# A change to a kernel

A Trainium2 kernel in Tile. Each change is traced through the code before it is run; then its result is given, and at the end why.

## The inputs

From the reference program:

~~~python
D_MODEL = 1024
BATCH = 1
SEQ = 512
DEPTH = 1
DA_HEADS = 4
DA_QK_DIM = 64
DA_V_DIM = 2 * DA_QK_DIM
SB_HEADS = 8
SB_DIM = 64
DIL_PAIRS = ((128, 1), (512, 4), (2048, 16))
DIL_GROUPS = len(DIL_PAIRS)
DIL_HEADS_PER_GROUP = 4
DIL_HEADS = DIL_GROUPS * DIL_HEADS_PER_GROUP
DIL_DIM = 128
N_BRANCHES = 3
Q_BLOCK = 128
D_FF = 4 * D_MODEL
PLE_DIM = 256
REL_BUCKETS = 32
REL_MAX_DIST = 2048
BIAS_HEADS = DA_HEADS + DIL_HEADS
DEEPNORM_ALPHA = (2 * DEPTH) ** 0.25
DEEPNORM_BETA = (8 * DEPTH) ** -0.25
LN_EPS = 1e-5
RMS_EPS = 1e-5
IN_SIZES = (
    DA_HEADS * 2 * DA_QK_DIM, DA_HEADS * 2 * DA_QK_DIM, DA_HEADS * DA_V_DIM,
    SB_HEADS * SB_DIM, SB_HEADS * SB_DIM, SB_HEADS * SB_DIM,
    DIL_HEADS * DIL_DIM, DIL_HEADS * DIL_DIM, DIL_HEADS * DIL_DIM,
    N_BRANCHES * D_MODEL,
)
VALUE_SLOTS = (2, 5, 8)
IN_COLS = sum(IN_SIZES)
DA_OUT = DA_HEADS * DA_V_DIM
SB_OUT = SB_HEADS * SB_DIM
DIL_OUT = DIL_HEADS_PER_GROUP * DIL_DIM
def setup_inputs(seed: int = 0) -> dict:
    key = jax.random.key(seed)
    ks = jax.random.split(key, 20)
    f32 = jnp.float32
    nrm = lambda k, shape, s: jax.random.normal(k, shape, f32) * s
    col_scale = jnp.concatenate([jnp.full((s,), DEEPNORM_BETA if idx in VALUE_SLOTS else 1.0, f32)
                                 for idx, s in enumerate(IN_SIZES)])
    return {
        "x": nrm(ks[0], (BATCH, SEQ, D_MODEL), 1.0),
        "p": nrm(ks[1], (DEPTH, BATCH, SEQ, PLE_DIM), 1.0),
        "w_in": nrm(ks[2], (DEPTH, D_MODEL, IN_COLS), D_MODEL ** -0.5) * col_scale,
        "da_lambda": nrm(ks[3], (DEPTH, 4, DA_QK_DIM), 0.1),
        "da_norm": 1.0 + nrm(ks[4], (DEPTH, DA_V_DIM), 0.02),
        "w_branch_da": nrm(ks[5], (DEPTH, DA_OUT, D_MODEL), DA_OUT ** -0.5),
        "w_branch_sb": nrm(ks[6], (DEPTH, SB_OUT, D_MODEL), SB_OUT ** -0.5),
        "w_branch_dil": nrm(ks[7], (DEPTH, DIL_OUT, D_MODEL), DIL_OUT ** -0.5),
        "w_out": nrm(ks[8], (DEPTH, D_MODEL, D_MODEL), D_MODEL ** -0.5 * DEEPNORM_BETA),
        "ln1_g": 1.0 + nrm(ks[9], (DEPTH, D_MODEL), 0.02),
        "ln1_b": nrm(ks[10], (DEPTH, D_MODEL), 0.02),
        "w_up": nrm(ks[11], (DEPTH, D_MODEL, D_FF), D_MODEL ** -0.5),
        "w_down": nrm(ks[12], (DEPTH, D_FF, D_MODEL), D_FF ** -0.5 * DEEPNORM_BETA),
        "w_ple_gate": nrm(ks[13], (DEPTH, D_MODEL, D_MODEL), D_MODEL ** -0.5),
        "w_ple": nrm(ks[14], (DEPTH, PLE_DIM, D_MODEL), PLE_DIM ** -0.5 * DEEPNORM_BETA),
        "ln2_g": 1.0 + nrm(ks[15], (DEPTH, D_MODEL), 0.02),
        "ln2_b": nrm(ks[16], (DEPTH, D_MODEL), 0.02),
        "rel_bias": nrm(ks[17], (REL_BUCKETS, BIAS_HEADS), 0.3),
    }
def setup_inputs(seed=0):
    import zlib
    import numpy as np
    out = dict(_drawn_inputs(seed))
    spreads = {}
    factors = {'da_lambda': 8.0,
     'da_norm': 22.946,
     'ln1_g': 2.783,
     'ln1_b': 2.817,
     'ln2_g': 8.232,
     'ln2_b': 8.189,
     'w_branch_dil': 3.966}
    for name, (base, spread) in spreads.items():
        noise = np.random.default_rng([zlib.crc32(name.encode()), seed]).standard_normal(out[name].shape)
        drawn = base * np.exp(spread * noise) if base else spread * noise
        out[name] = __import__('jax').numpy.asarray(drawn.astype(out[name].dtype))
    for name, factor in factors.items():
        out[name] = (out[name] * factor).astype(out[name].dtype)
    return out
~~~

## The kernel

This version passes the check below. Parts that the changes do not touch are left out, as marked.

~~~python
import math
from collections import deque
from contextlib import ExitStack
import numpy as np
import concourse.bass as bass
from concourse import mybir
from concourse.masks import make_identity
F32 = mybir.dt.float32
F32R = mybir.dt.float32r
BF16 = mybir.dt.bfloat16
AF = mybir.ActivationFunctionType
OP = mybir.AluOpType
S = 512
D = 1024
P = 128
FF = 4096
ALPHA = 2.0 ** 0.25
EPS = 1e-5
LAM_INIT = 0.8 - 0.6 * math.exp(0.0)
NEG = -1.0e30
REL_BUCKETS = 32
REL_MAX_DIST = 2048
OFF = {}
# ... lines 24 to 45 left out
def trunk(tc, a, out):
    nc = tc.nc
    es = ExitStack()
    with es:
        big = es.enter_context(tc.tile_pool(name="big", bufs=64))
        ring = es.enter_context(tc.tile_pool(name="ring", bufs=1))
        one = es.enter_context(tc.tile_pool(name="one", bufs=1))
        psum = es.enter_context(tc.tile_pool(name="psum", bufs=1, space=bass.MemoryType.PSUM))
        dram = es.enter_context(tc.tile_pool(name="dram", bufs=1, space=bass.MemoryType.DRAM))
        nc.scalar.preload_act_table_set("natural_log_exp_and_others")
        NSLOT = 43
        uid = [0]
        def nm(s):
            uid[0] += 1
            return f"{s}_{uid[0]}"
        def slot(name, dt=F32):
            return big.tile([P, 512], dt, name=nm(name), tag="s", bufs=NSLOT)
        def small(name, n):
            return one.tile([P, n], F32, name=nm(name), tag=f"sm{n}", bufs=12)
        def mm_bank():
            return psum.tile([P, 512], F32, name=nm("mm"), tag="mm", bufs=2)
        def at_bank():
            return psum.tile([P, 512], F32, name=nm("at"), tag="at", bufs=6)
        def mm3(ps, wh, wl, xh, xl, start, stop):
            nc.tensor.matmul(ps, wh, xh, start=start, stop=False, skip_group_check=True)
            nc.tensor.matmul(ps, wh, xl, start=False, stop=False, skip_group_check=True)
            nc.tensor.matmul(ps, wl, xh, start=False, stop=stop, skip_group_check=True)
        flip = [0]
        def cp(o, i):
            flip[0] ^= 1
            if flip[0]:
                nc.scalar.copy(o, i)
            else:
                nc.vector.tensor_copy(o, i)
        def split_psum(ps, name, scale=1.0):
            h = slot(name + "h", F32R)
            lo = slot(name + "l", F32R)
            nc.scalar.activation(h, ps, AF.Copy, scale=scale)
            nc.vector.scalar_tensor_tensor(lo, ps, scale, h.bitcast(F32), op0=OP.mult, op1=OP.subtract)
            return h, lo
        def sub_hi(o, ps, sc, hi):
            nc.vector.scalar_tensor_tensor(o, ps, sc, hi.bitcast(F32), op0=OP.mult, op1=OP.subtract)
        A, B = slice(0, 64), slice(64, 128)
        def evac_stacked(ps, name, sc):
            ta, tb = slot(name + "a", F32R), slot(name + "b", F32R)
            nc.scalar.activation(ta[A], ps[A], AF.Copy, scale=sc)
            nc.scalar.activation(tb[B], ps[B], AF.Copy, scale=sc)
            sub_hi(ta[B], ps[A], sc, ta[A])
            sub_hi(tb[A], ps[B], sc, tb[B])
            return ta, tb
        def evac_twice(ps, name, sc):
            ta, tb, lo = slot(name + "a", F32R), slot(name + "b", F32R), slot(name + "l", F32R)
            nc.scalar.activation(ta[A], ps[A], AF.Copy, scale=sc)
            nc.scalar.activation(tb[B], ps[B], AF.Copy, scale=sc)
            sub_hi(lo[A], ps[A], sc, ta[A])
            sub_hi(lo[B], ps[B], sc, tb[B])
            nc.vector.tensor_copy(ta[B], ta[A].bitcast(F32))
            nc.vector.tensor_copy(tb[A], tb[B].bitcast(F32))
            return ta, tb, lo
        def mm_pair(ps, st, tw, side, cs, cm, start, stop):
            rs = (A, B)[side]
            nc.tensor.matmul(ps, st[side][:, cs], tw[side][:, cm], start=start, stop=False, skip_group_check=True)
            nc.tensor.matmul(ps, st[side][rs, cs], tw[2][rs, cm], start=False, stop=stop, skip_group_check=True)
        RING, RAW = 8, 3
        chunks = []
        st = {"dma": 0, "split": 0, "freed": 0}
        def chunk(src, w):
            c = {"src": src, "w": w}
            chunks.append(c)
            return c
        def issue_dma():
            c = chunks[st["dma"]]
            r = ring.tile([P, 1024], F32, name=nm("raw"), tag="raw", bufs=RAW)
            c["raw"] = r[:, :c["w"]]
            nc.sync.dma_start(c["raw"], c["src"])
            st["dma"] += 1
        def issue_split():
            c = chunks[st["split"]]
            w = c["w"]
            if c.get("dst") is None:
                h = ring.tile([P, 1024], F32R, name=nm("wh"), tag="wh", bufs=RING)
                lo = ring.tile([P, 1024], F32R, name=nm("wl"), tag="wl", bufs=RING)
                parts = [(h[:, :w], lo[:, :w], 0, w)]
                c["h"], c["l"] = parts[0][:2]
            else:
                parts = c["dst"]
            for h, lo, a0, a1 in parts:
                raw = c["raw"][:, a0:a1]
                nc.scalar.copy(h, raw)
                nc.vector.tensor_sub(lo, raw, h.bitcast(F32))
            st["split"] += 1
        def pump(limit, most=2):
            n = 0
            while n < most and st["split"] < len(chunks) and st["split"] < limit + RING:
                while st["dma"] < len(chunks) and st["dma"] < st["split"] + RAW:
                    issue_dma()
                issue_split()
                n += 1
            while st["dma"] < len(chunks) and st["dma"] < st["split"] + RAW:
                issue_dma()
        items = []
        def item(cs, mm, ev, n=24, need=None):
            items.append({"c": cs, "mm": mm, "ev": ev, "need": need})
        xhT = one.tile([P, 8, 512], F32R, name="xhT", tag="XH", bufs=1)
        xlT = one.tile([P, 8, 512], F32R, name="xlT", tag="XL", bufs=1)
        xh = [xhT[:, k, :] for k in range(8)]
        xl = [xlT[:, k, :] for k in range(8)]
        xt = a["xT"]
        for i in range(4):
            c = chunk(xt[:, 2 * i:2 * i + 2, :].rearrange("p k t -> p (k t)"), 1024)
            c["x"] = i
        T = {}
        V = {}
        gate_raw = {}
        scale = {"da_q": 0.125, "sb_q": 0.125, "dl_q": 128.0 ** -0.5}
        def t_item(nt, name, j):
            c = chunk(a["wt"][nt].rearrange("p k m -> p (k m)"), 1024)
            def mm(ps):
                for k in range(8):
                    s = slice(k * P, k * P + P)
                    mm3(ps, c["h"][:, s], c["l"][:, s], xh[k], xl[k], k == 0, k == 7)
            def ev(ps):
                sc = scale.get(name, 1.0)
                if name in ("sb_k", "da_q"):
                    T[name, j] = evac_stacked(ps, name, sc)
                elif name in ("sb_q", "da_k"):
                    T[name, j] = evac_twice(ps, name, sc)
                elif name == "gate":
                    t = slot("graw")
                    cp(t, ps)
                    gate_raw[j] = t
                else:
                    t = slot(name)
                    if j < 4:
                        o, i = t, ps
                    else:
                        o = t.rearrange("p (c n) -> p c n", c=4)
                        i = ps.rearrange("p (n c) -> p c n", c=4)
                    if name == "dl_q":
                        nc.scalar.activation(o, i, AF.Copy, scale=sc)
                    else:
                        nc.vector.tensor_copy(o, i)
                    T[name, j] = t
            item([c], mm, ev)
        def v_items(nv, name, g):
            cs = [chunk(a["wv"][nv, c].rearrange("p k n -> p (k n)"), 1024) for c in range(4)]
            for tt in range(4):
                def mm(ps, tt=tt):
                    for k in range(8):
                        c = cs[k // 2]
                        s = slice((k % 2) * 512, (k % 2) * 512 + 512)
                        if name == "dl_v" and g > 0:
                            x1, x2 = xh[k][:, tt::4], xl[k][:, tt::4]
                        else:
                            x1, x2 = xh[k][:, tt * P:tt * P + P], xl[k][:, tt * P:tt * P + P]
                        nc.tensor.matmul(ps, x1, c["h"][:, s], start=k == 0, stop=False)
                        nc.tensor.matmul(ps, x1, c["l"][:, s], start=False, stop=False)
                        nc.tensor.matmul(ps, x2, c["h"][:, s], start=False, stop=k == 7)
                def ev(ps, tt=tt):
                    if name == "sb_v":
                        v = [slot(name, F32R).rearrange("p (h two d) -> p h two d", two=2, d=64) for _ in range(2)]
                        pv = ps.rearrange("p (h d) -> p h d", d=64)
                        for i in range(2):
                            hs = slice(4 * i, 4 * i + 4)
                            nc.scalar.copy(v[i][:, :, 0, :], pv[:, hs, :])
                            nc.vector.tensor_sub(v[i][:, :, 1, :], pv[:, hs, :], v[i][:, :, 0, :].bitcast(F32))
# ... lines 212 to 217 left out
        nt = nv = 0
# ... lines 219 to 228 left out
        oT = {}
        oTs = {}
        merged = {}
        sg = {}
        def gate_sig(i, j):
            t = gate_raw.pop(8 * i + j)
            nc.scalar.activation(t, t, AF.Sigmoid)
            sg[i, j] = t
        def branch_items(j):
            c1 = chunk(a["wb1"][j].rearrange("p k m -> p (k m)"), 1024)
            c2 = chunk(a["wb2"][j].rearrange("p k m -> p (k m)"), 512)
            for i in range(3):
                def mm(ps, i=i):
                    c = c2 if i == 2 else c1
                    for k in range(4):
                        s = slice(((i % 2) * 4 + k) * P, ((i % 2) * 4 + k) * P + P)
                        h, lo = oTs[4 * i + k]
                        mm3(ps, c["h"][:, s], c["l"][:, s], h, lo, k == 0, k == 3)
                def ev(ps, i=i):
# ... lines 248 to 254 left out
                    if i == 2:
                        m = merged[j]
                        h = slot("mh", F32R)
                        lo = slot("ml", F32R)
                        nc.scalar.copy(h, m)
                        nc.vector.tensor_sub(lo, m, h.bitcast(F32))
                        merged[j] = (h, lo)
                item([c1, c2] if i == 2 else [], mm, ev, need=[c1, c2])
        first_branch = [None]
        LEAD = 2
        gates = [(j, i) for j in range(8) for i in range(3)]
        for j in range(LEAD):
            for i in range(3):
                t_item(nt, "gate", 8 * i + j)
                nt += 1
        first_branch[0] = len(items)
        for j in range(8):
            branch_items(j)
            if j + LEAD < 8:
                for i in range(3):
                    t_item(nt, "gate", 8 * i + j + LEAD)
                    nt += 1
        x1 = {}
        x1T = {}
        x1Tl = {}
        acc = {}
        lnc = {}
        def ln_consts(g, b):
            for n in (g, b):
                t = [slot(n) for _ in range(2)]
                for h in range(2):
                    src = a[n]
                    nc.gpsimd.dma_start(t[h], bass.AP(tensor=src.tensor, offset=src.offset + 512 * h,
                                                      ap=[[0, P], [1, 512]]))
                lnc[n] = t
        def layer_norm(ts, g, b, fin):
            s6 = one.tile([P, 2, 6], F32, name=nm("bn6"), tag="bn6", bufs=3)
            for h in range(2):
                nc.vector.bn_stats(s6[:, h, :], ts[h])
            mv = small("mv", 2)
            nc.vector.bn_aggr(mv, s6)
            r = small("lr", 2)
            nc.vector.tensor_scalar(r[:, 0:1], mv[:, 1:2], EPS, None, op0=OP.add)
            nc.gpsimd.tensor_tensor(r[:, 0:1], r[:, 0:1], mhalf, OP.pow)
            nc.vector.scalar_tensor_tensor(r[:, 1:2], mv[:, 0:1], -1.0, r[:, 0:1], op0=OP.mult, op1=OP.mult)
            for h in range(2):
                nc.scalar.activation(ts[h], ts[h], AF.Identity, bias=r[:, 1:2], scale=r[:, 0:1])
                nc.vector.tensor_mul(ts[h], ts[h], lnc[g][h])
                nc.vector.tensor_add(ts[h], ts[h], lnc[b][h])
                fin(h, ts[h])
        xn = {}
        def load_xn(tt):
            for h in range(2):
                t = slot("xn")
                nc.gpsimd.dma_start(t, a["xn"][:, tt, 512 * h:512 * h + 512])
                xn[tt, h] = t
        ln1_done = {}
        def wout_items():
            for half in range(2):
                cs = [chunk(a["wo"][half, c].rearrange("p k n -> p (k n)"), 1024) for c in range(4)]
                for tt in range(4):
                    def mm(ps, tt=tt, cs=cs):
                        for k in range(8):
                            c = cs[k // 2]
                            s = slice((k % 2) * 512, (k % 2) * 512 + 512)
                            h, lo = merged[k]
                            q = slice(tt * P, tt * P + P)
                            nc.tensor.matmul(ps, h[:, q], c["h"][:, s], start=k == 0, stop=False)
                            nc.tensor.matmul(ps, h[:, q], c["l"][:, s], start=False, stop=False)
                            nc.tensor.matmul(ps, lo[:, q], c["h"][:, s], start=False, stop=k == 7)
                    def ev(ps, tt=tt, half=half):
                        y = xn.pop((tt, half))
                        nc.vector.scalar_tensor_tensor(y, y, ALPHA, ps, op0=OP.mult, op1=OP.add)
                        x1[tt, half] = y
                        if half:
                            pending.append(ln1_gen(tt))
                    item(cs if tt == 3 else [], mm, ev, need=cs)
        def ln1_gen(tt):
            def fin(h, t):
                pass
            layer_norm([x1[tt, 0], x1[tt, 1]], "ln1_g", "ln1_b", fin)
            yield
            q = slice(tt * P, tt * P + P)
            if not x1T:
                bh = one.tile([P, 8, 512], F32R, name="x1hT", tag="XH", bufs=1)
                bl = one.tile([P, 8, 512], F32R, name="x1lT", tag="XL", bufs=1)
# ... lines 341 to 343 left out
            for h in range(2):
                tp = at_bank()
                for b in range(4):
                    nc.tensor.transpose(tp[:, b * P:b * P + P], x1[tt, h][:, b * P:b * P + P], ident)
                o = x1T["b"][:, 4 * h:4 * h + 4, q]
                t3 = tp.rearrange("p (k t) -> p k t", k=4)
# ... lines 350 to 358 left out
                    def mm(ps, tt=tt, half=half):
                        c = cs[half]
                        for k in range(2):
                            s = slice(k * 512, k * 512 + 512)
                            q = slice(tt * P, tt * P + P)
                            h, lo = pTs[k]
                            nc.tensor.matmul(ps, h[:, q], c["h"][:, s], start=k == 0, stop=False)
                            nc.tensor.matmul(ps, h[:, q], c["l"][:, s], start=False, stop=False)
                            nc.tensor.matmul(ps, lo[:, q], c["h"][:, s], start=False, stop=k == 1)
                    def ev(ps, tt=tt, half=half):
                        t = slot("ple")
                        cp(t, ps)
                        ple[tt, half] = t
                    item([cs[half]] if tt == 3 else [], mm, ev, need=cs)
        def pleg_items():
            for half in range(2):
                cs = [chunk(a["wg"][half, c].rearrange("p k n -> p (k n)"), 1024) for c in range(4)]
                for tt in range(4):
                    def mm(ps, tt=tt, cs=cs):
                        for k in range(8):
                            c = cs[k // 2]
                            s = slice((k % 2) * 512, (k % 2) * 512 + 512)
                            q = slice(tt * P, tt * P + P)
                            nc.tensor.matmul(ps, x1T[k][:, q], c["h"][:, s], start=k == 0, stop=False)
                            nc.tensor.matmul(ps, x1T[k][:, q], c["l"][:, s], start=False, stop=False)
                            nc.tensor.matmul(ps, x1Tl[k][:, q], c["h"][:, s], start=False, stop=k == 7)
                    def ev(ps, tt=tt, half=half):
                        g = slot("sg2")
                        nc.scalar.activation(g, ps, AF.Sigmoid)
                        nc.vector.tensor_mul(g, g, ple.pop((tt, half)))
                        t = x1[tt, half]
                        nc.vector.scalar_tensor_tensor(t, t, ALPHA, g, op0=OP.mult, op1=OP.add)
                        acc[tt, half] = t
                    item(cs if tt == 3 else [], mm, ev, need=cs)
        hid = {}
        NB = 4
        def mlp_items():
            def up(f):
                c = chunk(a["wu"][f].rearrange("p k m -> p (k m)"), 1024)
                def mm(ps):
                    for k in range(8):
                        s = slice(k * P, k * P + P)
                        mm3(ps, c["h"][:, s], c["l"][:, s], x1T[k], x1Tl[k], k == 0, k == 7)
                def ev(ps):
                    t = slot("hid")
                    nc.scalar.activation(t, ps, AF.Relu)
                    nc.vector.tensor_mul(t, t, t)
                    h = slot("hh", F32R)
                    lo = slot("hl", F32R)
                    nc.scalar.copy(h, t)
                    nc.vector.tensor_sub(lo, t, h.bitcast(F32))
                    hid[f] = (h, lo)
                item([c], mm, ev)
            def down(b):
                cs = [chunk(a["wd"][b * NB + f], 1024) for f in range(NB)]
                for tt in range(4):
                    for half in range(2):
                        def mm(ps, tt=tt, half=half):
                            q = slice(tt * P, tt * P + P)
                            s = slice(half * 512, half * 512 + 512)
                            for f in range(NB):
                                h, lo = hid[b * NB + f]
                                c = cs[f]
                                nc.tensor.matmul(ps, h[:, q], c["h"][:, s], start=f == 0, stop=False)
                                nc.tensor.matmul(ps, h[:, q], c["l"][:, s], start=False, stop=False)
                                nc.tensor.matmul(ps, lo[:, q], c["h"][:, s], start=False, stop=f == NB - 1)
                        def ev(ps, tt=tt, half=half):
                            t = acc[tt, half]
                            nc.vector.tensor_add(t, t, ps)
                            if b == FF // P // NB - 1 and half:
                                def fin(h, y):
                                    (nc.sync if h else nc.scalar).dma_start(
                                        out[0, tt * P:tt * P + P, 512 * h:512 * h + 512], y)
                                layer_norm([acc[tt, 0], acc[tt, 1]], "ln2_g", "ln2_b", fin)
                        item(cs if (tt, half) == (3, 1) else [], mm, ev, need=cs)
            nb = FF // P // NB
            for f in range(NB):
                up(f)
            for b in range(nb):
                if b + 1 < nb:
                    for f in range(NB):
                        up((b + 1) * NB + f)
                down(b)
        wout_at = len(items)
        ple_items()
        wout_items()
        pleg_items()
        mlp_items()
        for i in range(4):
            while st["dma"] < min(len(chunks), st["split"] + RAW):
                issue_dma()
            chunks[i]["dst"] = [(xh[2 * i + j], xl[2 * i + j], 512 * j, 512 * j + 512) for j in range(2)]
            issue_split()
        pump(4, 2)
        ident = one.tile([P, P], F32, name="ident")
        make_identity(nc, ident)
        identb = one.tile([P, P], BF16, name="identb")
        nc.vector.tensor_copy(identb, ident)
        mhalf = one.tile([P, 1], F32, name="mhalf")
        nc.vector.memset(mhalf, -0.5)
        ones_f = one.tile([P, P], F32, name="ones_f")
        nc.gpsimd.memset(ones_f, -1.0)
        ones_r = one.tile([P, P], F32R, name="ones_r")
        nc.vector.tensor_copy(ones_r, ones_f)
        tri_f = one.tile([P, P], F32, name="tri_f")
        nc.gpsimd.affine_select(tri_f, ones_f, pattern=[[-1, P]], compare_op=OP.is_ge, fill=0.0,
                                base=0, channel_multiplier=1)
        tri_r = one.tile([P, P], F32R, name="tri_r")
        nc.vector.tensor_copy(tri_r, tri_f)
        mask_f = one.tile([P, 2, P], F32, name="mask_f")
        nc.gpsimd.memset(mask_f, NEG)
        nc.gpsimd.affine_select(mask_f[:, 1, :], mask_f[:, 1, :], pattern=[[-1, P]], compare_op=OP.is_ge,
                                fill=0.0, base=0, channel_multiplier=1)
        mask_b = one.tile([P, 2, P], BF16, name="mask_b")
        nc.vector.tensor_copy(mask_b, mask_f)
        rel = one.tile([33, 16], F32, name="rel")
        nc.vector.memset(rel, NEG)
        nc.gpsimd.dma_start(rel[0:32, :], a["rel"])
        oh = [slot("oh") for _ in range(3)]
        ohd = a["onehot"]
        nc.gpsimd.dma_start(oh[0][:33, :], ohd[:, 0:512])
        nc.gpsimd.dma_start(oh[1][:33, :], ohd[:, 512:1024])
        nc.gpsimd.dma_start(oh[2][:33, :], ohd[:, 1024:1536])
        rv = dram.tile([16, 640], F32, name="rv")
        def rel_vec(cols, segs):
            for src, d0, n in segs:
                ps = at_bank()
                nc.tensor.matmul(ps[0:4, :n], rel[:, cols], src, start=True, stop=True)
                sb = one.tile([4, 512], F32, name=nm("rvs"), tag="rvs", bufs=2)
                nc.scalar.copy(sb[:, :n], ps[0:4, :n])
                nc.gpsimd.dma_start(rv[cols, d0:d0 + n], sb[:, :n])
        rel_vec(slice(0, 4), [(oh[0][:33, :], 0, 512), (oh[1][:33, 0:128], 512, 128)])
        rel_vec(slice(4, 8), [(oh[1][:33, 128:512], 0, 384)])
        rel_vec(slice(8, 12), [(oh[2][:33, 0:256], 0, 256)])
        rel_vec(slice(12, 16), [(oh[2][:33, 256:512], 0, 256)])
        def shifted(h0, n, m):
            outs = []
            per = 512 // m
            for i in range(0, n, per):
                t = slot("sh")
                s = rv[h0 + i:h0 + i + 1, 0:1]
                nc.gpsimd.dma_start(t.rearrange("p (h m) -> p h m", m=m),
                                    bass.AP(tensor=s.tensor, offset=s.offset,
                                            ap=[[1, P], [640, per], [1, m]]))
                f = slot("shf")
                nc.vector.tensor_copy(f.rearrange("p (h m) -> p h m", m=m)[:, :, ::-1],
                                      t.rearrange("p (h m) -> p h m", m=m))
                outs += [f[:, m * e:m * e + m] for e in range(per)]
            return outs
        tab_da = tab_g0 = tab_g1 = tab_g2 = None
        def tables():
            nonlocal tab_da, tab_g0, tab_g1, tab_g2
            tab_da = shifted(0, 4, 512)
            tab_g0 = shifted(4, 4, 256)
            tab_g1 = shifted(8, 4, 128)
            tab_g2 = shifted(12, 4, 128)
        lam = one.tile([P, 1], F32, name="lam")
        lamt = one.tile([P, 4, 64], F32, name="lamt")
        src = a["da_lambda"]
        nc.gpsimd.dma_start(lamt, bass.AP(tensor=src.tensor, offset=src.offset, ap=[[0, P], [64, 4], [1, 64]]))
        lp = one.tile([P, 2], F32, name="lp")
        for i in range(2):
            nc.vector.scalar_tensor_tensor(lamt[:, 2 * i, :], lamt[:, 2 * i, :], 1.0, lamt[:, 2 * i + 1, :],
                                           op0=OP.mult, op1=OP.mult, accum_out=lp[:, i:i + 1])
        nc.scalar.activation(lp, lp, AF.Exp)
        nc.vector.tensor_sub(lam, lp[:, 0:1], lp[:, 1:2])
        nc.vector.tensor_scalar(lam, lam, LAM_INIT, -1.0, op0=OP.add, op1=OP.mult)
        gcol = one.tile([P, 1], F32, name="gcol")
        nc.gpsimd.dma_start(gcol, a["da_norm"])
        nc.vector.tensor_scalar(gcol, gcol, 1.0 - LAM_INIT, None, op0=OP.mult)
        perm = [slot("perm") for _ in range(2)]
        for i in range(2):
            nc.gpsimd.dma_start(perm[i], a["perm"][:, 512 * i:512 * i + 512])
        exf = one.tile([P, 8], F32, name="exf")
        nc.gpsimd.dma_start(exf, a["exf"])
        pTs = {}
        def load_pT():
            for k in range(2):
                t = slot("pT")
                nc.gpsimd.dma_start(t, a["pT"][:, k, :])
                h = slot("pTh", F32R)
                lo = slot("pTl", F32R)
                nc.scalar.copy(h, t)
                nc.vector.tensor_sub(lo, t, h.bitcast(F32))
                pTs[k] = (h, lo)
        def sb_head(hd):
            pr, side = hd // 2, hd % 2
            rs = (A, B)[side]
            while ("sb_q", pr) not in T or ("sb_k", pr) not in T:
                yield
            blk = [(0, 0, 0, 512), (1, 1, 0, 384), (2, 2, 0, 256), (3, 2, 256, 256)]
            bank = [at_bank() for _ in range(3)]
            for kb, bi, c0, n in reversed(blk):
                ps = bank[bi][:, c0:c0 + n]
                mm_pair(ps, T["sb_k", pr], T["sb_q", pr], side, slice(kb * P, kb * P + P), slice(S - n, S),
                        kb != 2, False)
                if kb == 3:
                    nc.tensor.matmul(ps, identb, mask_b.rearrange("p a b -> p (a b)"), start=False, stop=False,
                                     skip_group_check=True)
                else:
                    nc.tensor.matmul(ps[:, 0:P], identb, mask_b[:, 1, :], start=False, stop=False,
# ... lines 560 to 562 left out
            for bi in (2, 1, 0):
# ... lines 564 to 566 left out
                nc.scalar.activation(e, ps, AF.Abs)
                nc.scalar.activation(e, e, AF.Exp, scale=-1.0)
                nc.scalar.activation(e, e, AF.Ln, bias=1.0)
                nc.vector.scalar_tensor_tensor(e, ps, 0.0, e, op0=OP.max, op1=OP.add)
                h = slot("sph", F32R)[:, :n]
                lo = slot("spl", F32R)[:, :n]
# ... lines 573 to 576 left out
            for kb, bi, c0, n in reversed(blk):
                ps = bank[bi][:, c0:c0 + n]
                for hl in (sph, spl):
                    nc.tensor.matmul(ps, tri_r, hl[bi][:, c0:c0 + n], start=False, stop=False, skip_group_check=True)
                for kb2, bi2, d0, n2 in blk[kb + 1:]:
                    for hl in (sph, spl):
                        nc.tensor.matmul(bank[bi][:, c0 + n - n2:c0 + n], ones_r, hl[bi2][:, d0:d0 + n2],
                                         start=False, stop=False, skip_group_check=True)
            ah, al = {}, {}
# ... lines 586 to 594 left out
            yield
            while ("sb_v", 0, 3) not in V:
                yield
            po = at_bank()
            for kb, bi, c0, n in blk:
                v = V["sb_v", 0, kb][hd // 4][:, hd % 4]
                nc.tensor.matmul(po[:, S - n:S], v.rearrange("p two d -> p (two d)"), ah[bi][:, c0:c0 + n],
                                 start=kb == 0, stop=False, skip_group_check=True)
                nc.tensor.matmul(po[A, S - n:S], v[:, 0, :], al[bi][:, c0:c0 + n], start=False, stop=kb == 3,
                                 skip_group_check=True)
            if 4 + pr not in oT:
                oT[4 + pr] = slot("oT")
            t = slot("ot")
            nc.scalar.copy(t[A], po[B, :])
            nc.vector.tensor_add(oT[4 + pr][rs, :], po[A, :], t[A])
            yield
        da_on = {}
        da_left = {}
        def da_block(hd, qb):
            while ("da_q", hd) not in T or ("da_k", hd) not in T:
                yield
            n = (qb + 1) * P
            nk = max(n, 256)
            lg, ssum, mx = [], small("ss", 2), small("mx", 2)
            for m in range(2):
                ps = at_bank()
                mm_pair(ps[:, :nk], T["da_q", hd], T["da_k", hd], m, slice(qb * P, qb * P + P), slice(0, nk),
                        True, True)
                t = slot("lg")[:, :n]
                nc.vector.tensor_tensor_reduce(out=t, in0=ps[:, :n], in1=tab_da[hd][:, 384 - 128 * qb:512],
                                               scale=1.0, scalar=-3.0e38, op0=OP.add, op1=OP.max,
                                               accum_out=mx[:, m:m + 1])
                lg.append(t)
            nc.vector.tensor_scalar(mx, mx, -1.0, None, op0=OP.mult)
            for m in range(2):
                nc.scalar.activation(lg[m], lg[m], AF.Exp, bias=mx[:, m:m + 1], accum_out=ssum[:, m:m + 1])
            r = small("rr", 2)
            nc.vector.reciprocal(r, ssum)
            nc.vector.tensor_mul(r[:, 1:2], r[:, 1:2], lam)
            nc.vector.tensor_scalar(lg[1], lg[1], r[:, 1:2], None, op0=OP.mult)
            nc.vector.scalar_tensor_tensor(lg[0], lg[0], r[:, 0:1], lg[1], op0=OP.mult, op1=OP.add)
            yield
            tp = at_bank()
            for b in range(qb + 1):
                nc.tensor.transpose(tp[:, b * P:b * P + P], lg[0][:, b * P:b * P + P], ident)
            wT = slot("wT")[:, :n]
            cp(wT, tp[:, :n])
            yield
            while ("da_v", 0, qb) not in V:
                yield
            po = at_bank()
            for kb in range(qb + 1):
                nc.tensor.matmul(po[:, :P], wT[:, kb * P:kb * P + P], V["da_v", 0, kb][:, hd * P:hd * P + P],
                                 start=kb == 0, stop=kb == qb)
            if hd not in da_on:
                da_on[hd] = slot("on")
                da_left[hd] = 4
            scr = one.tile([P, P], F32, name=nm("scr"), tag="scr", bufs=2)
            ss = small("ms", 1)
            nc.scalar.activation(scr, po[:, :P], AF.Square, accum_out=ss)
            nc.vector.tensor_scalar(ss, ss, 1.0 / P, EPS, op0=OP.mult, op1=OP.add)
            nc.gpsimd.tensor_tensor(ss, ss, mhalf, OP.pow)
            nc.vector.tensor_scalar(da_on[hd][:, qb * P:qb * P + P], po[:, :P], ss, None, op0=OP.mult)
            da_left[hd] -= 1
            yield
            if da_left[hd] == 0:
                tp = at_bank()
                for b in range(4):
                    nc.tensor.transpose(tp[:, b * P:b * P + P], da_on[hd][:, b * P:b * P + P], ident)
                oT[hd] = slot("oT")
                nc.scalar.activation(oT[hd], tp, AF.Copy, scale=gcol)
                yield
        def dil_head(hd):
            while any(("dl_q", 4 * g + hd) not in T or ("dl_k", 4 * g + hd) not in T for g in range(3)):
                yield
            q = [T["dl_q", 4 * g + hd] for g in range(3)]
            k = [T["dl_k", 4 * g + hd] for g in range(3)]
            stt = one.tile([P, 2, 8], F32, name=nm("st"), tag="st", bufs=4)
            L0 = [slot("L0"), slot("L0")]
            L12 = [slot("L12"), slot("L12")]
            pos = [(0, 0, P), (0, P, 256), (1, 0, 256), (1, 256, 256)]
            ps0 = [at_bank(), at_bank()]
            for qb, (bi, c0, n) in enumerate(pos):
                k0 = qb * P + P - n
                nc.tensor.matmul(ps0[bi][:, c0:c0 + n], q[0][:, qb * P:qb * P + P], k[0][:, k0:k0 + n],
                                 start=True, stop=True, skip_group_check=True)
            for qb, (bi, c0, n) in enumerate(pos):
                nc.vector.tensor_tensor_reduce(out=L0[bi][:, c0:c0 + n], in0=ps0[bi][:, c0:c0 + n],
                                               in1=tab_g0[hd][:, 256 - n:256], scale=1.0, scalar=-3.0e38,
                                               op0=OP.add, op1=OP.max, accum_out=stt[:, 0, 4 + qb:5 + qb])
            nm0 = small("nm", 8)
            nc.vector.tensor_scalar(nm0[:, 4:8], stt[:, 0, 4:8], -1.0, None, op0=OP.mult)
            for qb, (bi, c0, n) in enumerate(pos):
                nc.scalar.activation(L0[bi][:, c0:c0 + n], L0[bi][:, c0:c0 + n], AF.Exp,
                                     bias=nm0[:, 4 + qb:5 + qb], accum_out=stt[:, 1, 4 + qb:5 + qb])
            yield
            ps12 = [at_bank(), at_bank()]
            for g in range(2):
                for c in range(4):
                    s = slice(c * P, c * P + P)
                    nc.tensor.matmul(ps12[g][:, s], q[1 + g][:, s], k[1 + g][:, s], start=True, stop=True,
                                     skip_group_check=True)
            ma = small("ma", 4)
            for c in range(4):
                s = slice(c * P, c * P + P)
                for g in range(2):
                    o = L12[c // 2][:, (c % 2) * 256 + g * P:(c % 2) * 256 + g * P + P]
                    tab = (tab_g1, tab_g2)[g][hd]
                    nc.vector.tensor_tensor_reduce(out=o, in0=ps12[g][:, s], in1=tab, scale=1.0,
                                                   scalar=-3.0e38 if g == 0 else ma[:, c:c + 1], op0=OP.add,
                                                   op1=OP.max,
                                                   accum_out=ma[:, c:c + 1] if g == 0 else stt[:, 0, c:c + 1])
            nc.vector.tensor_scalar(nm0[:, 0:4], stt[:, 0, 0:4], -1.0, None, op0=OP.mult)
            for c in range(4):
                o = L12[c // 2][:, (c % 2) * 256:(c % 2) * 256 + 256]
                nc.scalar.activation(o, o, AF.Exp, bias=nm0[:, c:c + 1], accum_out=stt[:, 1, c:c + 1])
            r0 = one.tile([P, 4, 2, 4], F32, name=nm("r0"), tag="r0", bufs=2)
            nc.vector.tensor_mul(r0, stt[:, :, 4:8].rearrange("p a b -> p b a").unsqueeze(3).to_broadcast([P, 4, 2, 4]),
                                 exf[:, None, None, 0:4].to_broadcast([P, 4, 2, 4]))
            r1 = one.tile([P, 4, 2, 4], F32, name=nm("r1"), tag="r1", bufs=2)
# ... lines 715 to 723 left out
            oth = one.tile([P, 2, 8], F32, name=nm("ot"), tag="ot", bufs=2)
# ... lines 725 to 728 left out
            ex = one.tile([P, 2, 8], F32, name=nm("ex"), tag="ex", bufs=2)
# ... lines 730 to 749 left out
            for half in range(2):
                tp = at_bank()
                lst = [(kb, qb) for kb in (2 * half, 2 * half + 1) for qb in (kb, kb + 1) if qb < 4]
                for i, (kb, qb) in enumerate(lst):
                    nc.tensor.transpose(tp[:, i * P:i * P + P], src0[qb, kb], ident)
                t = slot("pt0")
                cp(t[:, :len(lst) * P], tp[:, :len(lst) * P])
                t0.append(t)
            yield
            t12 = []
            for g in range(2):
                tp = at_bank()
                for c in range(4):
                    nc.tensor.transpose(tp[:, c * P:c * P + P],
                                        L12[c // 2][:, (c % 2) * 256 + g * P:(c % 2) * 256 + g * P + P], ident)
                t = slot("pt12")
                cp(t, tp)
                t12.append(t)
            yield
            while any(("dl_v", g, 3) not in V for g in range(3)):
                yield
            po = at_bank()
            hs = slice(hd * P, hd * P + P)
            for kb in range(4):
                n = 256 if kb < 3 else P
# ... lines 775 to 777 left out
            for g in range(2):
                for c in range(4):
                    nc.tensor.matmul(po[:, c::4], V["dl_v", 1 + g, c][:, hs], t12[g][:, c * P:c * P + P],
                                     start=False, stop=g == 1 and c == 3, skip_group_check=True)
            oTs[8 + hd] = split_psum(po, "oT")
            yield
        pending = []
        waiting = deque()
        for hd in range(8):
            waiting.append((3, sb_head(hd)))
        for hd in range(4):
            waiting.append((3, dil_head(hd)))
        for hd in range(4):
            for qb in range(4):
                waiting.append((2, da_block(hd, qb)))
        active = []
        BANKS = 6
        def step():
            while waiting and sum(w for w, _ in active) + waiting[0][0] <= BANKS:
                active.append(waiting.popleft())
            for e in list(active):
                try:
                    next(e[1])
                except StopIteration:
                    active.remove(e)
            for g in list(pending):
                try:
                    next(g)
                except StopIteration:
                    pending.remove(g)
        def split_out():
            for i in range(8):
                h = slot("oh", F32R)
                lo = slot("ol", F32R)
                nc.scalar.copy(h, oT[i])
                nc.vector.tensor_sub(lo, oT[i], h.bitcast(F32))
                oTs[i] = (h, lo)
        freed = 4
        prev = None
        for n, it in enumerate(items):
            if n == first_branch[0]:
                while active or waiting:
                    step()
                split_out()
            need = it["need"] or it["c"]
            while any("h" not in c for c in need):
                pump(freed, 1)
            if prev is not None:
                prev[0]["ev"](prev[1])
            if n == 6:
                tables()
            if n == wout_at - 4:
                ln_consts("ln1_g", "ln1_b")
                for tt in range(4):
                    load_xn(tt)
                load_pT()
            if n == wout_at + 24:
                ln_consts("ln2_g", "ln2_b")
            step()
            ps = mm_bank()
            it["mm"](ps)
            freed += len(it["c"])
            pump(freed)
            prev = (it, ps)
            if n + 1 < len(items) and n >= wout_at and pending:
                pass
        prev[0]["ev"](prev[1])
def _bucket(d):
    d = np.maximum(np.asarray(d, np.int64), 0)
    me = REL_BUCKETS // 2
    r = np.log(np.maximum(d, 1).astype(np.float32) / np.float32(me)) / np.float32(math.log(REL_MAX_DIST / me))
    large = me + (r * np.float32(REL_BUCKETS - me)).astype(np.int32)
    return np.where(d < me, d, np.minimum(large, REL_BUCKETS - 1))
def _constants():
    oh = np.zeros((33, 1536), np.float32)
    def fill(c0, n, dist, valid):
        b = np.where(valid, _bucket(dist), 32)
        oh[b, c0 + np.arange(n)] = 1.0
    d = np.arange(640) - 127
    fill(0, 640, d, d >= 0)
# ... lines 858 to 873 left out
    exf[i, 4 + i // 32] = 1.0
    return oh, perm.reshape(128, 1024), exf
def _layout(x, p, w_in, da_lambda, da_norm, w_branch_da, w_branch_sb, w_branch_dil, w_out, ln1_g, ln1_b,
            w_up, w_down, w_ple_gate, w_ple, ln2_g, ln2_b, rel_bias):
    c = np.ascontiguousarray
    x2, w_in = x[0], w_in[0]
    tiles, vs = [], []
# ... lines 881 to 888 left out
    def token_major(w):
        k = w.shape[0] // 256
        return c(w.reshape(k, 2, 128, 2, 512).transpose(3, 0, 2, 1, 4))
    def col_tiles(w):
        k, m = w.shape[0] // 128, w.shape[1] // 128
        return c(w.reshape(k, 128, m, 128).transpose(2, 1, 0, 3))
    oh, perm, exf = _constants()
# ... lines 896 to 914 left out
def kernel(**inputs):
# ... lines 916 to 922 left out
    for name, v in laid.items():
        arrays[f"in_{name}_dram"] = v
        args[name] = nc.dram_tensor(f"in_{name}_dram", v.shape, _mybir.dt.from_np(v.dtype),
                                    kind="ExternalInput").ap()
    out = nc.dram_tensor("out_0_dram", (1, S, D), F32, kind="ExternalOutput").ap()
# ... lines 928 to 932 left out
~~~

## The check

Each version is built for the chip and then run in the instruction-level simulator with its race detector on. The run must end, and the outputs must be finite and agree with the reference within bounds. A version can fail by a data race, a semaphore race, a deadlock, NaN or inf, wrong values, a read of memory that it has not written, or a refusal by the build. The simulator fills memory that was never written with NaN and refuses most reads of bytes that still belong to an earlier tile. Tile gives a tile its slot at its first write; tiles of one tag take their slots in the order in which the code first writes them, while other ready work may be reordered; a deadlock over slots is found when the kernel is built.

## Change 1, to the kernel above

~~~diff
--- before.py
+++ after.py
@@ -151,15 +151,21 @@
         xh = [xhT[:, k, :] for k in range(8)]
         xl = [xlT[:, k, :] for k in range(8)]
         xt = a["xT"]
-        for i in range(4):
+        def x_chunk(i):
             c = chunk(xt[:, 2 * i:2 * i + 2, :].rearrange("p k t -> p (k t)"), 1024)
-            c["x"] = i
+            c["dst"] = [(xh[2 * i + j], xl[2 * i + j], 512 * j, 512 * j + 512) for j in range(2)]
+            c["h"] = None
         T = {}
         V = {}
         gate_raw = {}
         scale = {"da_q": 0.125, "sb_q": 0.125, "dl_q": 128.0 ** -0.5}
         def t_item(nt, name, j):
+            if nt == 0:
+                x_chunk(0)
             c = chunk(a["wt"][nt].rearrange("p k m -> p (k m)"), 1024)
+            if nt == 0:
+                for i in range(1, 4):
+                    x_chunk(i)
             def mm(ps):
                 for k in range(8):
                     s = slice(k * P, k * P + P)
@@ -293,14 +299,13 @@
                 nc.vector.bn_stats(s6[:, h, :], ts[h])
             mv = small("mv", 2)
             nc.vector.bn_aggr(mv, s6)
-            r = small("lr", 2)
-            nc.vector.tensor_scalar(r[:, 0:1], mv[:, 1:2], EPS, None, op0=OP.add)
-            nc.gpsimd.tensor_tensor(r[:, 0:1], r[:, 0:1], mhalf, OP.pow)
-            nc.vector.scalar_tensor_tensor(r[:, 1:2], mv[:, 0:1], -1.0, r[:, 0:1], op0=OP.mult, op1=OP.mult)
+            r = small("lr", 1)
+            nc.vector.tensor_scalar(r, mv[:, 1:2], EPS, None, op0=OP.add)
+            nc.gpsimd.tensor_tensor(r, r, mhalf, OP.pow)
             for h in range(2):
-                nc.scalar.activation(ts[h], ts[h], AF.Identity, bias=r[:, 1:2], scale=r[:, 0:1])
-                nc.vector.tensor_mul(ts[h], ts[h], lnc[g][h])
-                nc.vector.tensor_add(ts[h], ts[h], lnc[b][h])
+                nc.vector.scalar_tensor_tensor(ts[h], ts[h], mv[:, 0:1], lnc[g][h], op0=OP.subtract, op1=OP.mult)
+            for h in range(2):
+                nc.vector.scalar_tensor_tensor(ts[h], ts[h], r, lnc[b][h], op0=OP.mult, op1=OP.add)
                 fin(h, ts[h])
         xn = {}
         def load_xn(tt):
@@ -444,12 +449,7 @@
         wout_items()
         pleg_items()
         mlp_items()
-        for i in range(4):
-            while st["dma"] < min(len(chunks), st["split"] + RAW):
-                issue_dma()
-            chunks[i]["dst"] = [(xh[2 * i + j], xl[2 * i + j], 512 * j, 512 * j + 512) for j in range(2)]
-            issue_split()
-        pump(4, 2)
+        pump(4, 6)
         ident = one.tile([P, P], F32, name="ident")
         make_identity(nc, ident)
         identb = one.tile([P, P], BF16, name="identb")
@@ -487,10 +487,6 @@
                 sb = one.tile([4, 512], F32, name=nm("rvs"), tag="rvs", bufs=2)
                 nc.scalar.copy(sb[:, :n], ps[0:4, :n])
                 nc.gpsimd.dma_start(rv[cols, d0:d0 + n], sb[:, :n])
-        rel_vec(slice(0, 4), [(oh[0][:33, :], 0, 512), (oh[1][:33, 0:128], 512, 128)])
-        rel_vec(slice(4, 8), [(oh[1][:33, 128:512], 0, 384)])
-        rel_vec(slice(8, 12), [(oh[2][:33, 0:256], 0, 256)])
-        rel_vec(slice(12, 16), [(oh[2][:33, 256:512], 0, 256)])
         def shifted(h0, n, m):
             outs = []
             per = 512 // m
@@ -508,6 +504,10 @@
         tab_da = tab_g0 = tab_g1 = tab_g2 = None
         def tables():
             nonlocal tab_da, tab_g0, tab_g1, tab_g2
+            rel_vec(slice(0, 4), [(oh[0][:33, :], 0, 512), (oh[1][:33, 0:128], 512, 128)])
+            rel_vec(slice(4, 8), [(oh[1][:33, 128:512], 0, 384)])
+            rel_vec(slice(8, 12), [(oh[2][:33, 0:256], 0, 256)])
+            rel_vec(slice(12, 16), [(oh[2][:33, 256:512], 0, 256)])
             tab_da = shifted(0, 4, 512)
             tab_g0 = shifted(4, 4, 256)
             tab_g1 = shifted(8, 4, 128)
@@ -541,6 +541,11 @@
                 nc.scalar.copy(h, t)
                 nc.vector.tensor_sub(lo, t, h.bitcast(F32))
                 pTs[k] = (h, lo)
+        def split_sb(pr):
+            h, lo = slot("oTh", F32R), slot("oTl", F32R)
+            nc.vector.tensor_copy(h, oT[4 + pr])
+            nc.vector.tensor_sub(lo, oT[4 + pr], h.bitcast(F32))
+            oTs[4 + pr] = (h, lo)
         def sb_head(hd):
             pr, side = hd // 2, hd % 2
             rs = (A, B)[side]
@@ -607,6 +612,8 @@
             t = slot("ot")
             nc.scalar.copy(t[A], po[B, :])
             nc.vector.tensor_add(oT[4 + pr][rs, :], po[A, :], t[A])
+            if side:
+                split_sb(pr)
             yield
         da_on = {}
         da_left = {}
@@ -661,8 +668,10 @@
                 tp = at_bank()
                 for b in range(4):
                     nc.tensor.transpose(tp[:, b * P:b * P + P], da_on[hd][:, b * P:b * P + P], ident)
-                oT[hd] = slot("oT")
-                nc.scalar.activation(oT[hd], tp, AF.Copy, scale=gcol)
+                h, lo = slot("oTh", F32R), slot("oTl", F32R)
+                nc.scalar.activation(h, tp, AF.Copy, scale=gcol)
+                nc.vector.scalar_tensor_tensor(lo, tp, gcol, h.bitcast(F32), op0=OP.mult, op1=OP.subtract)
+                oTs[hd] = (h, lo)
                 yield
         def dil_head(hd):
             while any(("dl_q", 4 * g + hd) not in T or ("dl_k", 4 * g + hd) not in T for g in range(3)):
@@ -791,7 +800,7 @@
             for qb in range(4):
                 waiting.append((2, da_block(hd, qb)))
         active = []
-        BANKS = 6
+        BANKS = 8
         def step():
             while waiting and sum(w for w, _ in active) + waiting[0][0] <= BANKS:
                 active.append(waiting.popleft())
@@ -805,32 +814,26 @@
                     next(g)
                 except StopIteration:
                     pending.remove(g)
-        def split_out():
-            for i in range(8):
-                h = slot("oh", F32R)
-                lo = slot("ol", F32R)
-                nc.scalar.copy(h, oT[i])
-                nc.vector.tensor_sub(lo, oT[i], h.bitcast(F32))
-                oTs[i] = (h, lo)
         freed = 4
         prev = None
         for n, it in enumerate(items):
             if n == first_branch[0]:
                 while active or waiting:
                     step()
-                split_out()
             need = it["need"] or it["c"]
             while any("h" not in c for c in need):
                 pump(freed, 1)
             if prev is not None:
                 prev[0]["ev"](prev[1])
+            pump(freed)
             if n == 6:
                 tables()
-            if n == wout_at - 4:
+            if n == wout_at - 9:
+                load_pT()
+            if n == wout_at - 1:
                 ln_consts("ln1_g", "ln1_b")
                 for tt in range(4):
                     load_xn(tt)
-                load_pT()
             if n == wout_at + 24:
                 ln_consts("ln2_g", "ln2_b")
             step()
~~~

### Trace

1. The hunks, in order.
 - x chunks: `x_chunk` is called from `t_item` at `nt == 0`, giving chunk order x0, wt0, x1, x2, x3. It touches tags raw, wh, wl and tiles xhT, xlT.
 - `layer_norm`: two DVE passes in place, with `r` now tag sm1.
 - Prologue: `pump(4, 6)` replaces the explicit loop.
 - `rel_vec` calls move into `tables()` (item 6). They touch the at banks, `oh` slots and `rv`.
 - `split_sb`, called in odd sb heads: two s slots per pair.
 - `da_block` tail: writes `oTh`/`oTl` from PSUM and drops `oT[hd]`.
 - `BANKS` goes from 6 to 8.
 - Main loop: `split_out` is gone, a `pump(freed)` is added, `load_pT` moves to `wout_at - 9`, and the ln1 constants and xn move to `wout_at - 1`.

2. x chunks. Are xh and xl written before the first matmul? The call order of the prologue items is in the left-out lines, so "the first item is `t_item(0, ...)`" is only likely. Given it, `pump(4, 6)` has limit 4 + 8 = 12 and makes six splits: x0, wt0, x1, x2, x3 and the next chunk. All of xh/xl is then written before item 0's `mm`. `c["h"] = None` does not confuse `issue_split`, which tests `c.get("dst")`, and no item lists an x chunk. Raw: a DMA is issued while `st["dma"] < st["split"] + RAW`, so three raw tiles are outstanding at most. Ring: four of the splits take no wh/wl tile, and `freed = 4` still covers exactly those, so at most eight weight tiles are unreleased. The added `pump(freed)` obeys the same limit. Closed.

3. `layer_norm`. (x - mean)*g, then times r plus b, equals the old result. `r` is [P, 1], matching `mhalf` [P, 1] in the `pow`. `fin` is called in the second loop, after the final write of `ts[h]`. Each operand is SBUF; the Trainium skill allows [P, 1] scalars read per partition on VectorE. Closed.

4. `rel_vec` in `tables()`. Is `tab_*` None at a first use? `waiting` begins with eight sb heads of weight 3. Two of them use 6, and a third would make 9 > 8. Six steps precede n = 6, and each sb head holds several yields, so no dil or da head reads a table before it is set. `rv` is written then read through Tile's tracked DRAM tile. The at banks are used and evacuated inside one call. The three `oh` slots live until item 6. Closed as far as the printed lines go.

5. `split_sb` and the da tail. For an odd head, `oT[4 + pr]` has rows A from head 2pr and rows B from the odd head. Can the odd head finish first? Both are admitted together in order and stepped in order, waiting on the same T and V, so the even one writes first. `lo` in the da tail has one PSUM input `tp`, scalar `gcol`, and SBUF `h`: one PSUM tensor input. Branch items read `oTs[0..11]`, all set, since `first_branch` drains `active` and `waiting`. Closed.

6. `BANKS = 8` against six at banks. Do banks stay held across yields? In the printed code these at tiles are evacuated before the yield (da: `ps`, `tp`, `po`; dil: `ps0`, `tp`, `po`). Parts of sb_head and dil_head are left out. The printed lines show no cycle over banks. More s slots may be live at once, but the item order is hidden and that total cannot be formed. Left open.

7. `load_pT` at `wout_at - 9`. From `first_branch`, the items are b0 g2, b1 g3, b2 g4, b3 g5, b4 g6, b5 g7, b6, b7: six groups of 3 + 3, then 3 + 3, total 42. So `wout_at - 9` is offset 33, the first gate item of j = 7. The previous item, b5 with i = 2, has just had its `ev`.

8. Live s slots at that point. `oTs` has 12 pairs = 24, all read again by b6 and b7. `merged[0..5]` is `(h, lo)` each = 12, read by wout. `gate_raw` for j = 6 is 3, read by the evs of b6. Total 39 of 43. Without the move, the three graw tiles of j = 7 make 42, which agrees with the constant `NSLOT = 43`.

9. What `load_pT` adds. For k = 0: t, h, lo reach 42; t is then released, leaving 41. For k = 1: t makes 42 and h makes 43. `nc.vector.tensor_sub(lo, t, h.bitcast(F32))` needs a 44th slot while `t` is still held, because that instruction reads `t`. Even granting it, the four pT halves plus three graw make 39 + 4 + 3 = 46.

10. The old code also overcommitted at `wout_at - 4`: 24 + 12 + partial j = 6 (2) + j = 7 (3) = 41, then 4 + 8 + 6 more tiles. Why did that pass? After that point the remaining mms are b6 i = 2 and b7, reading only `oTs`. Their evs' reads of `ps` need the already written gate slots; the only visible new slots are `mh`/`ml`, written after `ps` has been used. (Part of that `ev` is left out.) So mm banks recycle, b7 runs as ready work, and 24 `oTs` slots are released. The blocked DMA tiles then get their slots.

11. Does the same escape exist at `wout_at - 9`? The items after it are g7 i = 0, 1, 2, whose `ev` does `t = slot("graw")`, `cp(t, ps)`. Those tiles follow pT's `lo` in the first-write order of tag s, so they cannot take a slot before it. The mm tag has `bufs=2`: g7 i = 0 and i = 1 fill both banks, and neither is evacuated. g7 i = 2 needs a bank, and mm tiles are also first written in code order, so b6 and b7 cannot start. Then none of the 24 `oTs` is released, nor the j = 6 gates. `merged` waits for wout, pT's pieces for ple, and `t` for `lo`. The cycle closes: lo → slot → oTs → b7 → mm bank → graw → slot after lo.

12. Could something else free a slot? `perm`, tables, T and V tiles were last used by heads drained before `first_branch`, so they are already uncounted. The hidden lines of the branch `ev` could only add temporaries; the 39 rest on printed holders. At least three fewer holders would be needed to carry 46, and none is visible.

13. Remaining main loop. The ln1 constants and xn at `wout_at - 1` come when b7's last mm is next, so they can wait for its release. `load_pT` precedes the ple items that read `pTs`. Closed.

14. Weighing. The x chunk order and `BANKS` rest partly on hidden lines and show no fault. The slot cycle of steps 9 to 11 is fixed by code order, occurs on every schedule, and is met when the kernel is built. The forecast is a deadlock over tag s at the early `load_pT`.

Verdict before the run: it deadlocks (chance of passing: 6 in 100).

### Result

The version deadlocked.

~~~text
DeadlockException: Deadlock detected!
Tile pTl_1086_5278 (needed by I-5280, InstTensorTensor from kernel.py::542) is waiting for a slot of tag 's' of pool 'big' (bufs=43); all of that tag's slots are held by graw_1059_5138, graw_1064_5171, graw_1069_5204, mh_1001_4779, mh_1027_4941, mh_1053_5103, mh_1079_5265, mh_949_4455, mh_975_4617, ml_1002_4780, ml_1028_4942, ml_1054_5104, ml_1080_5266, ml_950_4456, ml_976_4618, oTh_160_744, oTh_235_1087, oTh_304_1408, oTh_373_1729, oTh_502_2472, oTh_514_2536, oTh_592_2989, oTh_671_3375, oTh_761_3725, oTh_844_4060, oTh_907_4298, oTh_937_4390, oTl_161_745, oTl_236_1088, oTl_305_1409, oTl_374_17 [cut]
Tile mm_1097_5347 (needed by I-5348, InstMatmult from kernel.py::70) is waiting for a slot of tag 'mm' of pool 'psum' (bufs=2); all of that tag's slots are held by mm_1087_5281, mm_1092_5314.
Tile wh_1098_5372 (needed by I-5374, InstTensorCopy from kernel.py::134) is waiting for a slot of tag 'wh' of pool 'ring' (bufs=8); all of that tag's slots are held by wh_1050_5094, wh_1056_5132, wh_1061_5165, wh_1066_5198, wh_1073_5250, wh_1076_5256, wh_1088_5306, wh_1093_5339.
Tile raw_1100_5376 (needed by I-5377, InstDMACopy from kernel.py::120) is waiting for a slot of tag 'raw' of pool 'ring' (bufs=3); all of that tag's slots are held by raw_1078_5260, raw_1090_5310, raw_1095_5343.
If the tiles on a line above must be live at the same time, raise bufs= for their tag or give some of them another tag.
  line 931, in kernel: with _tile.TileContext(nc) as tc:
~~~

## Trying a fix

Steps 9 and 11 found it: pTl_1086_5278 is the 44th tile of tag s, and mm_1097_5347 finds both mm banks held by mm_1087_5281 and mm_1092_5314. load_pT has to follow the last graw writes; wout_at - 4 does, and keeps it ahead of the ln1 loads.

~~~diff
--- before.py
+++ after.py
@@ -829,5 +829,5 @@
             if n == 6:
                 tables()
-            if n == wout_at - 9:
+            if n == wout_at - 4:
                 load_pT()
             if n == wout_at - 1:
~~~

At wout_at - 4 every graw tile is allotted and written ahead of pT, and the remaining branch matmuls need only oTs. They release its 24 slots, so pTl can follow. Only 6 tiles are requested here, against 18 in the passing kernel. Later, 16 merged, 4 pT, 4 ln1, 8 xn and 8 ple tiles make 40 of 43. Hidden branch temporaries and the untested rest of the change remain the risk. Chance of passing: 85 in 100.

The patched version passed the check.

The run confirms that the version passes the check with `load_pT()` at `wout_at - 4`; it was not run on a chip. The patch cures the fault and gives up the earlier place, five items sooner. "Has to follow the last graw writes" is too strong: that holds at most while the pT tiles stay in tag `s`. "The 44th tile of tag s" means the 44th that would be held at once, since the tag serves many more tiles over the kernel. A call at `wout_at - 1`, before `ln_consts`, should also do, but is untested. No run tested the other hunks alone.

## Why change 1 failed

The deciding rule is Tile's: tiles of one tag take their slots in the order in which the code first writes them. A tile that has to wait for a slot must not stand before later writes of the same tag if no slot can be released until those writes are done. Here `pTl` stood before the `graw` writes of `j = 7`, without which the `mm` banks stay full and the matmuls that release `oTs` cannot run. Before the change, `load_pT()` stood after all gate items, so the matmuls still to come could run and release the `oTs` slots while it waited.

On a chip. The build stops while the instructions are being ordered, so no program exists and nothing reaches a chip.

The trace in hindsight. Steps 7 to 9 and 11 decided it. The message agrees as far as it is printed: it names three `graw`, six `mh`, six `ml` and twelve `oTh` tiles, and is cut among the `oTl` tiles, so the four pT holders of step 9 come from the code alone. Step 8's use of the `j = 6` gates rested on the left-out lines of the branch `ev`; the message bears it out. Step 2 rested on a left-out item order and step 6 left `BANKS = 8` open. The patched version keeps both and passed, so neither is a second fault for the check. The pass at `wout_at - 4` fits step 10's account of the older call, though no message shows how its slots came free.

To carry over. When a load that takes several slots of a shared tag is moved earlier, count the live tiles at its new place, and check whether a later write under the same tag, such as a PSUM evacuation, must run before the tiles that hold those slots can be released.
